# A change to a kernel

A Trainium2 kernel in raw Bass. Each change is traced through the code before it is run; then its result is given, and at the end why.

## The inputs

From the reference program:

~~~python
D_MODEL = 1024
BATCH = 1
SEQ = 256
DEPTH = 2
N_MIXERS = 2
N_HEADS = 8
HEAD_DIM = D_MODEL // N_HEADS
ATTN_WIDTH = N_HEADS * HEAD_DIM
BLOCK = 256
TOPK_BLOCKS = 3
QUERY_CHUNK = 32
CONV_WIDTH = 3
D_FF = int(math.ceil((8 * D_MODEL / 3) / 256) * 256)
N_ATTN_LAYERS = (DEPTH + 1) // 2
N_CONV_LAYERS = DEPTH // 2
EPS = 1e-6
N_A_LAYERS = DEPTH // 2
N_B_LAYERS = DEPTH - N_A_LAYERS
MIX_W = D_MODEL
MEM_LEN = 256
MEM_HEADS = 4
MEM_HEAD_DIM = 64
MEM_W = MEM_HEADS * MEM_HEAD_DIM
SEQ_MIX_W = MIX_W - MEM_W
HGRN_EXPAND = 128
HGRN_HEADS = SEQ_MIX_W // HGRN_EXPAND
HGRN_DK = HGRN_EXPAND
HGRN_DV = SEQ_MIX_W // HGRN_HEADS
HGRN_CHUNK = 64
SB_HEAD_DIM = 64
SB_HEADS = SEQ_MIX_W // SB_HEAD_DIM
SB_BLOCK = 128
A_IN_W = 4 * SEQ_MIX_W + MEM_W
B_IN_W = SEQ_MIX_W + MEM_W
N_GROUPS = 4
EXPERTS_PER_GROUP = 4
N_EXPERTS = N_GROUPS * EXPERTS_PER_GROUP
TOP_K_IN_GROUP = 2
D_EXPERT = 256
DEEPNORM_ALPHA = (2 * DEPTH) ** 0.25
DEEPNORM_BETA = (8 * DEPTH) ** -0.25
def setup_inputs(seed=0):
    out = dict(first_inputs(seed))
    for name, value in second_inputs(seed + 1).items():
        if name != "x":
            out[name + "_2"] = value
    return out
def setup_inputs(seed=0):
    import zlib
    import numpy as np
    out = dict(_drawn_inputs(seed))
    spreads = {}
    factors = {'norm_mix': 3.464,
     'norm_ffn': 4.515,
     'q_gain': 8.0,
     'k_gain': 8.0,
     'mem_2': 3.461,
     'a_gnorm_2': 8.0,
     'w_mem_kv_2': 2.999,
     'b_group_2': 8.0,
     'b_router_2': 8.0}
    for name, (base, spread) in spreads.items():
        noise = np.random.default_rng([zlib.crc32(name.encode()), seed]).standard_normal(out[name].shape)
        drawn = base * np.exp(spread * noise) if base else spread * noise
        out[name] = __import__('jax').numpy.asarray(drawn.astype(out[name].dtype))
    for name, factor in factors.items():
        out[name] = (out[name] * factor).astype(out[name].dtype)
    return out
~~~

## The kernel

This version passes the check below. Parts that the changes do not touch are left out, as marked.

~~~python
import math
from contextlib import ExitStack, contextmanager
import concourse.bass as bass
from concourse import mybir
F32 = mybir.dt.float32
F32R = mybir.dt.float32r
U8 = mybir.dt.uint8
I32 = mybir.dt.int32
ALU = mybir.AluOpType
ACT = mybir.ActivationFunctionType
AX = mybir.AxisListType
P = 128
S = 256
TT = S // P
D = 1024
KT = D // P
NC = 512
UK = 4
# ... lines 19 to 26 left out
GRP = 4
OVER = GRP - 1
NTILE = NEXP + OVER
# ... lines 30 to 38 left out
        self.sem, self.n, self.per, self.it = sem, 0, 0, None
    def value(self, ahead=0):
        return self.n + ahead if self.it is None else self.it * self.per + (self.n + ahead)
    def up(self, by=1):
        self.n += by
        return self.value()
# ... lines 45 to 73 left out
def build(nc, A, out):
    ctx = ExitStack()
    with ctx:
        def sb(name, shape, dt=F32):
            return ctx.enter_context(nc.sbuf_tensor(name, shape, dt))
        def sem(name):
            return ctx.enter_context(nc.semaphore(name))
# ... lines 81 to 86 left out
        FT = sb("features", [P, 20, S])
# ... lines 88 to 93 left out
        W = sb("scratch", [P, 41 * 256])
# ... lines 95 to 97 left out
        Z = sb("small", [P, 8 * 256])
        ah = sb("act_high", [P, 2, S], F32R)
        al = sb("act_low", [P, 2, S], F32R)
        ident = sb("ident", [P, P])
        ones = sb("ones", [P, P])
# ... lines 103 to 106 left out
        scol = sb("silu_c", [P, 8])
# ... lines 108 to 117 left out
        cring = W[:, 0:16 * 256].rearrange("p (s k n) -> p s k n", s=2, k=UK)
        accw = W[:, 16 * 256:32 * 256].rearrange("p (c n) -> p c n", n=NC)
        gb = W[:, 32 * 256:40 * 256].rearrange("p (g n) -> p g n", g=2)
        pfx = W[:, 0:6 * 256].rearrange("p (h t) -> p h t", h=HG)
        sfx = W[:, 6 * 256:12 * 256].rearrange("p (h t) -> p h t", h=HG)
        qd = W[:, 12 * 256:18 * 256].rearrange("p (h t) -> p h t", h=HG)
        kd = W[:, 18 * 256:24 * 256].rearrange("p (h t) -> p h t", h=HG)
        scD = W[:, 24 * 256:30 * 256].rearrange("p (h t) -> p h t", h=HG)
        scX = W[:, 30 * 256:33 * 256].rearrange("p (h t) -> p h t", h=HG)
        nstrict = W[:, 24 * 256:24 * 256 + 384]
        nones = W[:, 26 * 256:26 * 256 + P]
        mk = W[:, 33 * 256:37 * 256].rearrange("p (l b m) -> p l b m", l=2, b=2)
        mv = W[:, 37 * 256:41 * 256].rearrange("p (l t n) -> p l t n", l=2, t=2)
        lnv = W[:, 0:8 * 256].rearrange("p (g n) -> p g n", g=2)
        mstrict = W[:, 8 * 256:8 * 256 + 384]
        rw = W[:, 10 * 256:10 * 256 + 160].rearrange("p (k n) -> p k n", k=KT)
        rbias = W[:, 11 * 256:11 * 256 + 20]
        rt = W[:, 12 * 256:20 * 256]
# ... lines 136 to 144 left out
        rw_both = rt[:, 512:832].rearrange("p (k n) -> p k n", k=KT)
        rw_gained, rw_shifted = rw_both[:, :, 0:20], rw_both[:, :, 20:40]
        chosen_by = rt[:, 408:448].rearrange("p (t c) -> p t c", t=TT)
        uses, group_hot = chosen_by[:, :, 0:NEXP], chosen_by[:, :, NEXP:NEXP + GRP]
        least = rt[:, 2004:2020]
        in_windows = FT[:, :, :].rearrange("p (w a) t -> p w (a t)", a=4).rearrange("p w (k s) -> p w k s", s=P)
        ps = ctx.enter_context(nc.psum_tensor("ps", [P, 8, 512], F32))
        raw_loaded = [sem(f"raw_loaded{i}") for i in range(RAW)]
        cols_loaded = sem("cols_loaded")
        small_loaded = sem("small_loaded")
        masks_loaded = sem("masks_loaded")
        x_loaded = sem("x_loaded")
        ada_first = [sem(f"ada_first{i}") for i in range(6)]
        ada_loaded = [sem(f"ada_loaded{i}") for i in range(2)]
        row_loaded = sem("row_loaded")
        mem_loaded = sem("mem_loaded")
        mem_turned = sem("mem_turned")
        mem_high = sem("mem_high")
        mem_low = sem("mem_low")
        mem_stored = sem("mem_stored")
        mem_back = sem("mem_back")
        h_split = sem("h_split")
        l_split = sem("l_split")
        unit_used = sem("unit_used")
        act_step = sem("act_step")
        dve_step = sem("dve_step")
# ... lines 171 to 176 stand in the diff
        stat_ready = sem("stat_ready")
        x0_ready = sem("x0_ready")
        row0_ready = sem("row0_ready")
        xn_ready = sem("xn_ready")
        xt_ready = sem("xt_ready")
        v_ready = sem("v_ready")
# ... lines 183 to 249 left out
        scores_cleared = sem("scores_cleared")
        late_taken = sem("late_taken")
        row1_ready = sem("row1_ready")
        x0_summed = sem("x0_summed")
        x1_summed = sem("x1_summed")
# ... lines 255 to 266 stand in the diff
        def mod(which):
            return modA[:, 8 * which:8 * which + 8], modB[:, 8 * which:8 * which + 8]
        def shifted_parts(g):
            return Z[:, 512 * g:512 * g + 512].rearrange("p (k t) -> p k t", k=2)
        def ln_cols(kind, layer):
            o = C_LN + 32 * kind + 8 * layer
# ... lines 273 to 275 left out
        spare = FT[:, 16:20, :].rearrange("p k t -> p (k t)")
        def moba_wave(w):
            heads = []
            for h in (2 * w, 2 * w + 1):
                q, k, v = FT[:, h, :], FT[:, 8 + h, :], tv[:, :, h * P:(h + 1) * P]
                heads.append(dict(
                    scores=((0, P, q[:, 0:P], k[:, 0:P]), (P, 3 * P, q[:, P:S], k[:, 0:S])),
                    masked=(0, 2 * P), outs=((0, S, v[:, 0, :], 0), (P, S, v[:, 1, :], 2 * P))))
            return dict(heads=heads, w=3 * P, spans=((0, P), (P, 3 * P)), turns=((0, 0), (P, P), (2 * P, 2 * P)),
                        blk=2 * w, nb=2, rows=P, turned=[two_rows(x) for x in (W[:, 20 * 256:24 * 256], W[:, 16 * 256:20 * 256], spare, W[:, 20 * 256:24 * 256])],
                        prob=[two_rows(spare), tv[:, :, NC:2 * NC], two_rows(Z[:, 0:1024]), two_rows(Z[:, 1024:2048])][w])
        def mem_wave(l, w):
            heads = []
            for a in range(2):
                r = slice(64 * a, 64 * a + 64)
                q, k = FT[r, 18 + w, :], mk[r, l, w, :]
                v = mv[:, l, :, 128 * w + 64 * a:128 * w + 64 * a + 64]
                heads.append(dict(
                    scores=((0, S, q[:, 0:P], k), (S, 2 * S, q[:, P:S], k)), masked=(),
                    outs=((0, S, v[:, 0, :], 0), (0, S, v[:, 1, :], 2 * P))))
            places = [W[:, o * 256:o * 256 + 1024].rearrange("p (a c) -> p a c", a=2) for o in (16, 20)] if l else \
                [FT[:, 12:16, :].rearrange("p (a k) t -> p a (k t)", a=2), tv[:, :, 0:NC]]
            return dict(heads=heads, w=4 * P, spans=((0, S), (S, 2 * S)),
# ... lines 299 to 316 left out
        def sb_buf(w):
            x = FT[:, :, :].rearrange("p k t -> p (k t)")[:, 3072 + (w % 4) * 768:] if w % 4 < 2 else Z[:, (w % 4 - 2) * 1024:]
# ... lines 319 to 332 left out
        def block_decay(m):
# ... lines 334 to 336 left out
            return W[:, o:o + 1536 // m].rearrange("p (h b) -> p h b", h=HG)
# ... lines 338 to 344 left out
            return slice(3 * u, 3 * u + 3)
        def gather_bank(k):
            return ps[:, 4 + k // 2, (k % 2) * S:(k % 2 + 1) * S]
        def level_bank(l, u):
            return 4 + 2 * u
        @block.sync
# ... lines 351 to 371 stand in the diff
                u = n[0] + j
                slot = u % RAW
                if u >= RAW or hsp.it is not None:
                    sp.wait_ge(h_split, hsp.up())
                    sp.wait_ge(l_split, lsp.up())
                sp.dma_start(dst_a(raw[slot]), src_a).then_inc(raw_loaded[slot], 16)
                sp.dma_start(dst_b(raw[slot]), src_b).then_inc(raw_loaded[slot], 16)
# ... lines 379 to 384 left out
            def two_columns(wa, c0, wb, c1):
                va, vb = (w.rearrange("(k p) n -> p k n", p=P) for w in (wa, wb))
# ... lines 387 to 398 left out
            def ffn(chunks, gu, dn):
                gu(0, 0)
                n[0] += 2
                loops, rest = divmod(chunks - 1, 2)
                with looped(sp, loops, {hsp: 6, lsp: 6}) as it:
# ... lines 404 to 417 left out
            def moe(layer):
# ... lines 419 to 438 left out
                sp.wait_ge(over_ready, layer + 1)
# ... lines 440 to 451 left out
            for c in (0, 2, 1, 3, 4, 5):
                columns(A["w_qkv"][0], c * NC, NC)
                if c == 1:
                    for dst, src in ((ntri[:, :], A["k_ntri"]), (mcausal[:, :], A["k_causal"]),
                                     (levels_in, A["k_levels"])):
                        sp.dma_start(dst, src).then_inc(masks_loaded, 16)
# ... lines 458 to 468 left out
            sp.wait_ge(mem_low, 4)
            for kept, part in zip(mem_kept, (mem_h, mem_l)):
                sp.dma_start(kept, part[:, :, :].bitcast(F32)).then_inc(mem_stored, 16)
            for c0, c1 in ((4 * MIX, MIX), (MIX + FW, None), (0, None), (NC, 2 * MIX + NC), (2 * MIX, None), (3 * MIX, None)):
                if c1 is None:
                    columns(A["a_w_in_2"][0], c0, NC)
                else:
                    two_columns(A["a_w_in_2"][0], c0, A["a_w_in_2"][0], c1)
            columns(A["a_w_in_2"][0], 3 * MIX + NC, FW)
            for c in range(2):
                columns(A["w_o_2"][0], c * NC, NC)
            moe(0)
            columns(A["w_mem_kv_2"][1], 0, NC)
            w_kv, w_q = A["w_kv_shared_2"], A["b_w_in_2"][0]
            two_columns(w_q, MIX, w_kv, NC)
            columns(w_kv, 0, NC)
            columns(w_q, 0, NC)
            two_columns(w_q, NC, w_kv, MIX + NC)
            columns(w_kv, MIX, NC)
            for c in range(2):
                columns(A["w_o_2"][1], c * NC, NC)
# ... lines 490 to 492 left out
            for t in range(TT):
                sp.wait_ge(x_ready, xrd.up())
                sp.dma_start(out.rearrange("b (t p) d -> p (b t) d", p=P)[:, t, :], xs[:, t, :]).then_inc(out_done, 16)
            sp.wait_ge(out_done, 32)
        @block.gpsimd
        def _(pool):
            used = Count(ada_used)
            def ada(layer, c0, c1):
                v = A["w_ada"][layer].rearrange("(k p) n -> p k n", p=P)
                def chunk(c):
                    for q in range(2):
                        pool.wait_ge(ada_used, used.up())
                        pool.dma_start(cring[:, q, :, :], v[:, q * UK:(q + 1) * UK, bass.ds(c * NC, NC)]) \
# ... lines 506 to 511 stand in the diff
                    c0 = 5
                with looped(pool, c1 - c0, {used: 2}) as it:
                    chunk(it + c0)
            def gate_rows(layer):
                for g, c0 in enumerate((2 * D, 5 * D)):
                    pool.dma_start(gb[:, g, :], A["b_ada"][layer:layer + 1, c0:c0 + D].to_broadcast([P, D])) \
# ... lines 518 to 529 left out
            def ln_rows(kind, layer):
                pool.dma_start(lnv[:, 0, :], A[f"ln_{kind}_g_2"][layer:layer + 1, :].to_broadcast([P, D])) \
                    .then_inc(row_loaded, 16)
                pool.dma_start(lnv[:, 1, :], A[f"ln_{kind}_b_2"][layer:layer + 1, :].to_broadcast([P, D])) \
                    .then_inc(row_loaded, 16)
            def router_rows(layer):
# ... lines 536 to 539 left out
                pool.dma_start(rbias[:, 0:4], A["b_group_2"][layer:layer + 1, :].to_broadcast([P, 4])) \
                    .then_inc(row_loaded, 16)
                pool.dma_start(rbias[:, 4:20], A["b_router_2"][layer:layer + 1, :].to_broadcast([P, 16])) \
# ... lines 543 to 549 left out
            def apply_rows(turns):
                pool.wait_ge(x_ready, xrd.up())
                pool.wait_ge(xt_ready, 4 * turns - 4)
                first = {7: 1, 9: GRP + 1}
                pool.wait_ge(row_loaded, ROWS[turns])
                for t in range(TT):
                    if turns != 8:
                        pool.wait_ge(scattered, first[turns] + 2 * t)
# ... lines 558 to 563 left out
                    elif turns != 8:
                        pool.wait_ge(scattered, first[turns] + 1)
                    else:
                        pool.wait_ge(unit_used, PLAN["kv"] + 3 + 4 * t)
                    pool.tensor_tensor(xs[:, t, :], xs[:, t, :], lnv[:, 1, :], ALU.add).then_inc(ln_applied if t else pool_step, 1)
# ... lines 569 to 582 left out
        def _(act):
# ... lines 584 to 696 left out
                act.activation(xs[:, 1, :], xs[:, 1, :], ACT.Identity, bias=st[:, 7:8], scale=st[:, 5:6]).then_inc(x_ready, 1)
                act.wait_ge(x_ready, xrd.up())
            act.wait_ge(cols_loaded, 16)
            scr = Count(sc_ready)
            act.activation(scol[:, :], cols[:, C_C:C_C + 8], ACT.Exp, scale=-1.0).then_inc(sc_ready, 1)
            scr.up()
# ... lines 703 to 708 stand in the diff
            lin = [0]
            flip = [0]
            def pair(b=0, e=2):
                o = 2 * ((lin[0] + flip[0]) % 2)
                return ps[:, o + b:o + e, :]
# ... lines 714 to 717 left out
            sq, rs = Z[:, 0:1024], Z[:, 1024:2048]
# ... lines 719 to 755 left out
            def values_out(c):
                act.activation(tv[:, :, c * NC:(c + 1) * NC], pair(), ACT.Copy).then_inc(lin_evac, 1)
# ... lines 758 to 815 left out
            def ffn(ph, chunks, with_mem=False):
                def silu():
                    act.wait_ge(unit_used, used.up())
                    act.activation(Z[:, 0:512].rearrange("p (t n) -> p t n", t=2), ps[:, 0:2, 0:FW], ACT.Silu).then_inc(sil_ready, 1)
# ... lines 820 to 858 left out
            def gated_high(g):
                act.activation(hh[:, 4 * g:4 * g + 4, :], Z[:, 1024 * g:1024 * g + 1024].rearrange("p (k t) -> p k t", k=4), ACT.Copy).then_inc(hh_ready, 1)
# ... lines 861 to 897 left out
            def features(b0, nb, func, last=True, skip=0, scale=1.0):
                src = pair().rearrange("p a (b t) -> p (a b) t", t=S)[:, skip:skip + nb, :]
                act.activation(FT[:, b0:b0 + nb, :], src, func, scale=scale).then_inc(lin_evac if last else act_step, 1)
# ... lines 901 to 945 left out
            act.activation(FT[:, 6:12, :], sfx, ACT.Exp, bias=st[:, 64:65], scale=-1.0).then_inc(exp_ready, 1)
# ... lines 947 to 952 left out
            act.activation(W[:, 18 * 256:18 * 256 + 1512], W[:, 18 * 256:18 * 256 + 1512], ACT.Exp).then_inc(exp_ready, 1)
# ... lines 954 to 984 left out
            act.activation(hh[:, HG:HG + 2, :], FT[:, 18:20, :], ACT.Copy).then_inc(hh_ready, 1)
# ... lines 986 to 1029 left out
            def moe(ph, scale, shift):
# ... lines 1031 to 1057 left out
                def silu():
                    act.wait_ge(unit_used, used.up())
                    act.activation(Z[:, 0:FW], ps[:, 0, 0:FW], ACT.Silu).then_inc(sil_ready, 1)
# ... lines 1061 to 1187 left out
            for i in range(2, SBH // 2 + 3):
# ... lines 1189 to 1196 left out
                if i == 5:
                    act.activation(hh[:, HG:HG + 2, :], FT[:, 18:20, :], ACT.Copy).then_inc(hh_ready, 1)
# ... lines 1199 to 1209 left out
        def _(dve):
# ... lines 1211 to 1230 left out
            accd, usedd = Count(ada_acc), Count(ada_used)
# ... lines 1232 to 1260 left out
            dve.wait_ge(dve_step, step.up())
            dve.wait_ge(sc_ready, 1)
            dve.tensor_scalar(scol[:, :], scol[:, :], 1.0, None, ALU.add).then_inc(dve_step, 1)
            dve.wait_ge(dve_step, step.up())
            dve.reciprocal(scol[:, :], scol[:, :]).then_inc(dve_step, 1)
# ... lines 1266 to 1271 stand in the diff
                    dve.wait_ge(ada_loaded[q], 16 * (g - 3) if it is None else it * 32 + 16 * (g - 3))
                    for k in range(UK):
                        w, s = cring[:, q, k, :], scol[:, UK * q + k:UK * q + k + 1]
                        if q == k == 0:
                            i = dve.tensor_scalar(acc, w, s, None, ALU.mult)
                        else:
                            i = dve.scalar_tensor_tensor(acc, w, s, acc, ALU.mult, ALU.add)
                        i.then_inc(ada_used if k == UK - 1 else ada_acc, 1)
                        dve.wait_ge(ada_used if k == UK - 1 else ada_acc, (usedd if k == UK - 1 else accd).up())
            ft_acc = FT[:, :, :].rearrange("p (c a) t -> p c (a t)", a=2)
            def acc_of(layer, c):
                if layer == 0:
                    return ft_acc[:, c % 10, :] if c < 4 or c >= 10 else layer0_acc(c)
                return ft_acc[:, c + 2, :] if c < 8 else accw[:, c - 4, :]
            msum, mtk = Count(mod_sums), Count(mod_taken)
            def mod_cols(layer, which, bank):
                dve.wait_ge(mod_sums, msum.up())
# ... lines 1289 to 1292 left out
                dve.tensor_tensor(modB[:, o], m[:, 0:8], b[:, 0:8], ALU.add).then_inc(dve_step, 1)
                dve.wait_ge(dve_step, step.up())
                dve.tensor_tensor(modA[:, o], m[:, 8:16], b[:, 8:16], ALU.add).then_inc(dve_step, 1)
                dve.wait_ge(dve_step, step.up())
                dve.scalar_tensor_tensor(modA[:, o], modA[:, o], 1.0, gain, ALU.add, ALU.mult).then_inc(mod_taken, 1)
                dve.wait_ge(mod_taken, mtk.up())
            def mod_gate(g, bank):
                dve.wait_ge(mod_sums, msum.up())
                dve.tensor_tensor(gb[:, g, :], ps[:, bank:bank + 2, :].rearrange("p a b -> p (a b)"), gb[:, g, :], ALU.add).then_inc(mod_taken, 1)
# ... lines 1302 to 1327 left out
            def transposed_mod(scale, shift):
                for g in range(2):
                    dve.wait_ge(xt_ready, xt.up())
                    xt.up()
                    for q in range(2):
                        k = 2 * g + q
                        i = dve.tensor_scalar(Z[:, k * S:(k + 1) * S], ps[:, 4 + g, q * S:(q + 1) * S],
                                              scale[:, k:k + 1], shift[:, k:k + 1], ALU.mult, ALU.add)
# ... lines 1336 to 1340 left out
                    dve.tensor_tensor(hl[:, 2 * g:2 * g + 2, :], shifted_parts(g), hh[:, 2 * g:2 * g + 2, :].bitcast(F32),
                                      ALU.subtract).then_inc(h_ready, 1)
                    hr.up()
                for g in (2, 3):
                    low(g)
            def transposed_plain(bank=4):
# ... lines 1347 to 1368 stand in the diff
            ahead(0)
            rsr, nrm = Count(rs_ready), Count(normed)
            def qk_norm(c):
                dve.wait_ge(rs_ready, rsr.up())
                b = 4 * (0, 2, 1, 3)[c]
                f = FT[:, b:b + 4, :].rearrange("p k t -> p (k t)")
                gain = cols[:, C_KG:C_KG + 1] if c % 2 else st[:, 62:63]
                dve.scalar_tensor_tensor(f, f, gain, Z[:, 1024:2048], ALU.mult, ALU.mult).then_inc(normed, 1)
# ... lines 1377 to 1392 left out
            def probs(waves, w):
# ... lines 1394 to 1397 left out
                for t, (c0, c1) in enumerate(m["spans"]):
                    z = m["prob"][:, :, c0:c1]
                    r = st[:, 24 + 4 * b + t:28 + 4 * b:2].unsqueeze(2).to_broadcast([P, 2, c1 - c0])
# ... lines 1401 to 1452 left out
            def add_gated(g, after):
                for a in range(2):
                    for t in range(TT):
# ... lines 1456 to 1465 left out
                        dve.tensor_tensor(xs[:, t, c], xs[:, t, c], tv[:, t, c], ALU.add).then_inc(x_ready if last else x0_ready, 1)
# ... lines 1467 to 1478 left out
            def ffn(ph, chunks, weight, extra=None, first_extra=None, tail=None):
                def product(c, r=0):
                    dve.wait_ge(sil_ready, silr.up())
                    for t in range(TT):
                        sil = Z[:, t * FW:(t + 1) * FW]
                        up = ps[:, t, FW:2 * FW]
                        dve.scalar_tensor_tensor(
                            Z[:, 512 + t * FW:512 + (t + 1) * FW], sil, weight(t, c), up, ALU.mult, ALU.mult).then_inc(act_ready, 1)
# ... lines 1487 to 1544 left out
            for c in range(6):
# ... lines 1546 to 1557 left out
                if c in (2, 3):
                    f = cu[:, 4 * (c - 2):4 * (c - 1), :].rearrange("p k t -> p (k t)")
                    dve.tensor_tensor(f, f, Z[:, 1024 * (c % 2):1024 * (c % 2) + 1024], ALU.mult).then_inc(lin_taken, 1)
                    dve.wait_ge(lin_taken, ptk.up())
                    for k in range(4 * (c - 2), 4 * (c - 1)):
# ... lines 1563 to 1565 left out
                        dve.scalar_tensor_tensor(cy[:, k, 1:S], cu[:, k, 0:S - 1], w(1), cy[:, k, 1:S], ALU.mult, ALU.add).then_inc(dve_step, 1)
                        dve.wait_ge(dve_step, step.up())
                        dve.scalar_tensor_tensor(cy[:, k, 2:S], cu[:, k, 0:S - 2], w(0), cy[:, k, 2:S], ALU.mult, ALU.add).then_inc(dve_step, 1)
# ... lines 1569 to 1602 left out
            dve.scalar_tensor_tensor(sfx, f, 0.0, kd, ALU.max, ALU.add).then_inc(qk_in, 1)
            dve.wait_ge(qk_in, dkr.up())
            ahead(PLAN["a_in"] + 5)
            for m in (1, 2, 4, 8, 16, 32):
                pairs = block_decay(m).rearrange("p h (b c) -> p h b c", c=2)
                dve.tensor_tensor(block_decay(2 * m), pairs[:, :, :, 0], pairs[:, :, :, 1],
                                  ALU.add).then_inc(sums_ready if m == 32 else dve_step, 1)
# ... lines 1610 to 1632 left out
            for l in range(8):
                m = 2 ** max(l - 1, 0)
                for u in range(2):
                    hs = half_heads(u)
                    dve.wait_ge(lev_scores, levs.up())
                    if l:
                        qb, ka, nb = halves(qd[:, hs, :], m)[:, :, 1, :], halves(kk[:, hs, :], m)[:, :, 0, :], 3 * S // (2 * m)
                        dve.tensor_tensor(qb, qb, pair_decay(m, hs, 0).to_broadcast([P, nb, m]), ALU.mult).then_inc(dve_step, 1)
                        dve.wait_ge(dve_step, step.up())
                        dve.tensor_tensor(ka, ka, pair_decay(m, hs, 1).to_broadcast([P, nb, m]), ALU.mult).then_inc(dk_ready, 1)
# ... lines 1643 to 1649 left out
            dve.tensor_tensor(hl[:, HG:HG + 2, :], FT[:, 18:20, :], hh[:, HG:HG + 2, :].bitcast(F32), ALU.subtract).then_inc(ol_ready, 1)
# ... lines 1651 to 1677 left out
            def router_gain(layer):
# ... lines 1679 to 1684 left out
                if layer == 0:
                    dve.wait_ge(small_loaded, 32)
                    dve.scalar_tensor_tensor(slot_tri[:, :], ident[:, :], SLOT0, mstrict[:, 0:P], ALU.mult, ALU.add).then_inc(dve_step, 1)
                    step.up()
                    dve.tensor_tensor(join[:, :], ident[0:40, 0:20], ident[0:40, 20:40], ALU.add).then_inc(dve_step, 1)
# ... lines 1690 to 1694 left out
            def post_norm(after, last=False):
# ... lines 1696 to 1698 left out
                def quarter(t, a):
# ... lines 1700 to 1710 left out
                    dve.scalar_tensor_tensor(x, x, ALPHA, ps[:, 4 + 2 * t + a, :], ALU.mult, ALU.add).then_inc(done, 1)
                    dve.wait_ge(done, count.up())
                def quarter_stats(t, a):
                    o = 32 + 12 * t + 6 * a
                    dve.bn_stats(st[:, o:o + 6], xs[:, t, a * NC:(a + 1) * NC]).then_inc(dve_step, 1)
# ... lines 1716 to 1726 left out
                def router_terms():
                    base = rt[:, 928:948]
                    dve.wait_ge(router_shift, rsum.value(1))
                    dve.tensor_tensor(base, ps[:, 6, 20:40], rbias, ALU.add).then_inc(dve_step, 1)
# ... lines 1731 to 1754 left out
                if last:
                    dve.wait_ge(row_loaded, 368)
                    for t in range(TT):
# ... lines 1758 to 1763 left out
                        dve.scalar_tensor_tensor(x, x, st[:, 4 + t:5 + t], lnv[:, 1, :], ALU.mult, ALU.add).then_inc(x_ready, 1)
# ... lines 1765 to 1787 left out
            def sort_in():
# ... lines 1789 to 1791 left out
                for t in range(TT):
                    dve.scalar_tensor_tensor(lg[:, 20 * t:20 * t + 20], ps[:, 3, 20 * t:20 * t + 20], st[:, 4 + t:5 + t],
                                             rt[:, 960 + 20 * t:980 + 20 * t], ALU.mult, ALU.add).then_inc(dve_step, 1)
# ... lines 1795 to 1806 left out
                dve.tensor_tensor(g3(ex), g3(lg), mx.unsqueeze(2).to_broadcast([P, 10, 4]), ALU.subtract).then_inc(router_ready, 1)
# ... lines 1808 to 1818 left out
                dve.scalar_tensor_tensor(g3(negs), g3(sums[:, 2, 0:NEXP]), -4.0, group_ids[:, 24:28].unsqueeze(1).to_broadcast([P, GRP, 4]),
                                         ALU.mult, ALU.add).then_inc(dve_step, 1)
# ... lines 1821 to 1823 left out
                dve.tensor_tensor(g3(least), g3(negs), tops.unsqueeze(2).to_broadcast([P, GRP, 4]), ALU.is_equal).then_inc(dve_step, 1)
                done()
                dve.tensor_tensor(in_least, sums[:, :, 0:NEXP], least.unsqueeze(1).to_broadcast([P, 3, NEXP]), ALU.mult).then_inc(dve_step, 1)
                done()
                dve.tensor_reduce(of_least, in_least.rearrange("p r (g e) -> p r g e", e=4), AX.X, ALU.add).then_inc(dve_step, 1)
# ... lines 1829 to 1831 left out
                dve.tensor_tensor(others, others, of_least[:, TT:TT + 1, :].to_broadcast([P, TT, GRP]), ALU.add).then_inc(dve_step, 1)
# ... lines 1833 to 1835 left out
                def select(w0):
                    for t in range(TT):
                        dve.tensor_tensor(sel_r[t][:, w0 * P:(w0 + 2) * P].rearrange("p (w s) -> p w s", w=2),
                                          slots.unsqueeze(1).to_broadcast([P, 2, P]),
                                          place[:, t, w0:w0 + 2].unsqueeze(2).to_broadcast([P, 2, P]), ALU.is_equal).then_inc(sel_ready, 1)
# ... lines 1841 to 1848 left out
            def over_selection():
# ... lines 1850 to 1852 left out
                dve.tensor_scalar(over, over, -float(P), None, ALU.add).then_inc(dve_step, 1)
# ... lines 1854 to 1857 left out
            def over_start():
                many, base, last, at = rt[:, 352:356], rt[:, 360:361], rt[:, 361:362], rt[:, 468:484]
                behind, three, four = rt[:, 364:367], rt[:, 368:371], rt[:, 372:376]
                dve.tensor_reduce(many, g3(negs), AX.X, ALU.add).then_inc(dve_step, 1)
# ... lines 1862 to 1866 left out
                dve.tensor_tensor(g3(at), g3(at), many.unsqueeze(2).to_broadcast([P, GRP, 4]), ALU.mult).then_inc(dve_step, 1)
# ... lines 1868 to 1874 left out
                dve.tensor_scalar(three, group_ids[:, 28:28 + OVER], base, None, ALU.add).then_inc(dve_step, 1)
# ... lines 1876 to 1878 left out
                dve.tensor_tensor(three, three, behind, ALU.add).then_inc(dve_step, 1)
# ... lines 1880 to 1888 left out
                dve.tensor_tensor(gate, three, four[:, 0:3], ALU.add).then_inc(dve_step, 1)
# ... lines 1890 to 1893 left out
            def best_two():
# ... lines 1895 to 1899 left out
                dve.tensor_reduce(g3(beaten), pairs.rearrange("p g j i -> p g i j"), AX.X, ALU.add).then_inc(dve_step, 1)
                done()
                dve.tensor_reduce(g3(beats), pairs, AX.X, ALU.add).then_inc(dve_step, 1)
# ... lines 1903 to 1905 left out
                dve.tensor_tensor(g3(best), g3(beats), group_ids[:, 24:28].unsqueeze(1).to_broadcast([P, 10, 4]), ALU.is_gt).then_inc(dve_step, 1)
                done()
            def gates():
                sums = rt[:, 256:266]
                dve.wait_ge(exp_ready, exr.up())
                dve.tensor_reduce(sums, g3(ex), AX.X, ALU.add).then_inc(dve_step, 1)
# ... lines 1912 to 1914 left out
                dve.tensor_reduce(mx, g3(best), AX.X, ALU.add).then_inc(dve_step, 1)
# ... lines 1916 to 1921 left out
                dve.tensor_tensor(share, group_hot, by_tile(sums)[:, :, 0:1].to_broadcast([P, TT, GRP]), ALU.mult).then_inc(dve_step, 1)
# ... lines 1923 to 1925 left out
                for t in range(TT):
                    dve.tensor_tensor(g3(gate[:, t, :]), g3(best[:, 20 * t + 4:20 * t + 20]),
                                      share[:, t, :].unsqueeze(2).to_broadcast([P, 4, 4]), ALU.mult).then_inc(gates_ready if t else dve_step, 1)
                    dve.wait_ge(gates_ready if t else dve_step, (gtr if t else step).up())
            def gates_in():
# ... lines 1931 to 1933 left out
                dve.tensor_reduce(rt[:, 372:376], ps[:, 3, 128:128 + NEXP].rearrange("p (g e) -> p e g", e=4), AX.X, ALU.add).then_inc(dve_step, 1)
# ... lines 1935 to 2007 left out
            def sb_soft(w):
# ... lines 2009 to 2011 left out
                dve.scalar_tensor_tensor(nb, sb_scores(w), 0.0, nb, ALU.max, ALU.add).then_inc(dve_step, 1)
# ... lines 2013 to 2016 left out
            def sb_logs(w):
                dve.wait_ge(rest_ready, rr.up())
                dve.scalar_tensor_tensor(sb_buf(w), sb_scores(w), 0.0, nstrict.unsqueeze(1).to_broadcast([P, 2, 384]),
                                         ALU.min, ALU.add).then_inc(la_ready, 1)
# ... lines 2021 to 2033 left out
            for i in range(2, SBH // 2 + 3):
# ... lines 2035 to 2040 left out
                if i == 6:
                    dve.wait_ge(hh_ready, hhr.up())
                    dve.tensor_tensor(hl[:, HG:HG + 2, :], FT[:, 18:20, :], hh[:, HG:HG + 2, :].bitcast(F32), ALU.subtract).then_inc(ol_ready, 1)
# ... lines 2044 to 2049 left out
        def _(pe):
# ... lines 2051 to 2118 left out
            def turn_halves(fill):
                for t in range(TT):
                    pe.wait_ge(xn_ready, xn.up())
                    for g in (0, 2, 1, 3):
                        for k in range(2):
                            c = (2 * g + k) * P
                            i = pe.transpose(ps[:, 4 + g, k * S + t * P:k * S + (t + 1) * P], tv[:, t, c:c + P], ident[:, :])
# ... lines 2126 to 2128 left out
                    if t == 0:
                        keep_busy(fill, 0)
            usedd, msum, mtk = Count(ada_used), Count(mod_sums), Count(mod_taken)
            ft_acc = FT[:, :, :].rearrange("p (c a) t -> p c (a t)", a=2)
            def keep_busy(count, bank):
                for _ in range(count):
                    pe.matmul(ps[:, bank, 0:P], ones[:, :], ident[:, :], start=True, stop=True)
            def acc_of(layer, c):
                if layer == 0:
                    return ft_acc[:, c % 10, :] if c < 4 or c >= 10 else layer0_acc(c)
                return ft_acc[:, c + 2, :] if c < 8 else accw[:, c - 4, :]
            def mod_cols(layer, which, bank, cs=range(4)):
                for c in cs:
                    for q in range(4):
                        width = P if bank == 3 else 1
                        i = pe.matmul(ps[:, bank, 4 * c + q:4 * c + q + width], acc_of(layer, 6 * which + c)[:, q * P:(q + 1) * P],
                                      ones[:, 0:width], start=True, stop=True)
                if c == 3:
                    i.then_inc(mod_sums, 1)
                    msum.up()
            def mod_gate(layer, g, bank):
                for c in range(2):
# ... lines 2151 to 2183 stand in the diff
            sqs, rsr = Count(sq_sum), Count(rs_ready)
            def square_sums():
                for a in range(2):
                    i = pe.matmul(ps[:, 4 + a, :], ones[:, :], Z[:, a * 512:(a + 1) * 512], start=True, stop=True)
                i.then_inc(sq_sum, 1)
                sqs.up()
# ... lines 2190 to 2192 left out
            def scores(waves, banks, w):
                for a, m in enumerate(waves[w]["heads"]):
                    bank = score_banks(w, banks)[:, a, :]
                    for c0, c1, x, y in m["scores"]:
                        i = pe.matmul(bank[:, c0:c1], x, y, start=True, stop=not m["masked"], skip_group_check=True)
                        if m["masked"]:
                            i = pe.matmul(bank[:, c1 - P:c1], ident[:, :], mcausal[:, :], start=False, stop=True,
                                          skip_group_check=True)
                i.then_inc(s_ready, 1)
                sr.up()
            def mem_scores(l, evacuated):
                pe.wait_ge(lin_evac, evacuated)
                for w in range(2):
                    for a, m in enumerate(MEM[l][w]["heads"]):
                        for c0, c1, x, y in m["scores"]:
                            i = pe.matmul(ps[:, 4 + 2 * w + a, c0:c1], x, y, start=True, stop=True, skip_group_check=True)
# ... lines 2209 to 2211 left out
            def mem_turns(l, w):
                pe.wait_ge(p_ready, pr.up())
                for a in range(2):
                    for x, y in MEM[l][w]["turns"]:
                        i = pe.transpose(ps[:, 4 + 2 * w + a, y:y + P], MEM[l][w]["prob"][:, a, x:x + P], ident[:, :])
# ... lines 2217 to 2313 left out
            pe.wait_ge(ada_used, usedd.up(4))
# ... lines 2315 to 2329 left out
            pe.wait_ge(ada_used, usedd.up(8))
# ... lines 2331 to 2417 left out
            def ffn_gate(layer):
                pe.wait_ge(ada_used, usedd.up(4))
                mod_gate(layer, 1, 0)
            ffn("ffn0", NFF, before_last=lambda: ffn_gate(0))
            pe.wait_ge(ada_used, usedd.up(8))
# ... lines 2423 to 2426 left out
            for c in range(6):
                if c == 1:
                    pe.wait_ge(ada_used, usedd.up(4))
                    mod_gate(1, 0, 4)
                if c == 2:
                    pe.wait_ge(ada_used, usedd.up(4))
                elif c == 3:
                    pe.wait_ge(ada_used, usedd.up(4))
# ... lines 2435 to 2447 left out
            def mem_block(q, b, pair):
# ... lines 2449 to 2451 left out
                for k in range(UK):
                    m_h, m_l, w_h, w_l = mem_h[:, UK * q + k, :], mem_l[:, UK * q + k, :], wh[u][:, k, :], wl[u][:, k, :]
                    first, last = q == k == 0 and b % 2 == 0, q == 1 and k == UK - 1
# ... lines 2455 to 2590 left out
            def router():
# ... lines 2592 to 2603 left out
                for t in range(TT):
                    i = pe.matmul(ps[:, 3, 20 * t:20 * t + 20], router_out[:, t * P:(t + 1) * P], join[:, :], start=True, stop=True,
                                  skip_group_check=True)
# ... lines 2607 to 2612 left out
            def moe():
# ... lines 2614 to 2644 left out
                def other_windows():
                    pe.wait_ge(gather_taken, gtk.up(KT - 2))
# ... lines 2647 to 2667 left out
                def sel_turn():
                    pe.wait_ge(gather_taken, gtk.up(KT))
# ... lines 2670 to 2703 left out
                def down(c):
                    first, last = c % GRP == 0, c % GRP == GRP - 1 or c == NTILE - 1
# ... lines 2706 to 2784 left out
            def sb_outs(w):
# ... lines 2786 to 2788 left out
                for a in range(2):
# ... lines 2790 to 2792 left out
                    j = pe.matmul(o[:, P:S], tv[:, 1, 64 * h:64 * h + 64], nb[:, S:S + P], start=False, stop=True,
                                  skip_group_check=True)
# ... lines 2795 to 2862 left out
~~~

## The check

Each version is built for the chip and then run in the instruction-level simulator with its race detector on. The run must end, and the outputs must be finite and agree with the reference within bounds. A version can fail by a data race, a semaphore race, a deadlock, NaN or inf, wrong values, a read of memory that it has not written, or a refusal by the build. The simulator fills memory that was never written with NaN and refuses most reads of bytes that still belong to an earlier tile. The race detector takes semaphore waits and drains, with what follows from them, as order. Queue order serves between TensorE's matmuls and transposes, except in the row-tile case below; on another engine it does not order a compute instruction's write after an earlier compute instruction's read, whatever the distance. It also counts as data races, when nothing orders them, two engines on one PSUM bank and 32-partition quadrant, reads included; two matmuls from different row tiles of one tiling mode into one bank and quadrant; and two Pool instructions in which different Q7 cores both read or both write the same 16 partitions, the cores being counted from each operand's start partition. A wait on an engine's compute instruction covers its earlier compute instructions. Most reads of SBUF or PSUM bytes last written under another tensor's name are refused, padding included.

## Change 1, to the kernel above

~~~diff
--- before.py
+++ after.py
@@ -171,6 +171,9 @@
         ada_used = sem("ada_used")
         ada_acc = sem("ada_acc")
         sc_ready = sem("sc_ready")
+        wide_ready = sem("wide_ready")
+        mod_rows_low = sem("mod_rows_low")
+        mod_rows_high = sem("mod_rows_high")
         mod_sums = sem("mod_sums")
         mod_taken = sem("mod_taken")
         root_ready = sem("root_ready")
@@ -255,12 +258,11 @@
         mem_kept = [nc.dram_tensor(f"mem_kept_{name}", [P, KT, S], F32, kind="Internal").ap() for name in ("high", "low")]
         block = ctx.enter_context(nc.Block())
         used_until = PLAN["end"]
-        first_halves = [cring[:, 0, :, :], cring[:, 1, :, :],
-                        W[:, 16 * 256:24 * 256].rearrange("p (k n) -> p k n", k=UK),
-                        W[:, 24 * 256:32 * 256].rearrange("p (k n) -> p k n", k=UK),
-                        Z[:, :].rearrange("p (k n) -> p k n", k=UK),
-                        FT[:, 8:16, :].rearrange("p (k a) t -> p k (a t)", k=UK),
-                        cring[:, 0, :, :], cring[:, 1, :, :]]
+        first_rows = [cring[:, 0, :, :].rearrange("p k n -> p (k n)"), cring[:, 1, :, :].rearrange("p k n -> p (k n)"),
+                      W[:, 16 * 256:24 * 256], W[:, 24 * 256:32 * 256], Z[:, :], FT[:, 8:16, :].rearrange("p k t -> p (k t)"),
+                      FT[:, 0:8, :].rearrange("p k t -> p (k t)"), cring[:, 1, :, :].rearrange("p k n -> p (k n)")]
+        silu_wide = W[:, 32 * 256:33 * 256].rearrange("p (k m) -> p k m", k=KT)
+        mod_rows = FT[:, 0:2, :].rearrange("p a t -> p (a t)")
         levels_in = FT[:, 16:20, :].rearrange("p a t -> p (a t)")
         def layer0_acc(c):
             return accw[:, c - 4 if c < 6 else c - 2, :]
@@ -351,21 +353,18 @@
         def _(sp):
             xr = A["x"].rearrange("b (t p) d -> p (b t) d", p=P)
             wa = A["w_ada"][0].rearrange("(k p) n -> p k n", p=P)
-            def first_ada(h):
-                c, q = divmod(h, 2)
-                sp.dma_start(first_halves[h], wa[:, q * UK:(q + 1) * UK, c * NC:(c + 1) * NC]) \
-                    .then_inc(ada_first[h % 6], 16)
+            def first_ada(k):
+                sp.dma_start(first_rows[k], wa[:, k, 0:4 * NC]).then_inc(ada_first[k % 6], 16)
             sp.dma_start(cols[:, :], A["cols"]).then_inc(cols_loaded, 16)
             first_ada(0)
             first_ada(1)
             sp.dma_start(xs[:, :, :], xr).then_inc(x_loaded, 16)
             for dst, src in ((ident[:, :], A["k_ident"]), (ones[:, :], A["k_ones"])):
                 sp.dma_start(dst, src).then_inc(small_loaded, 16)
-            for h in range(2, 6):
-                first_ada(h)
-            for h in range(6, 8):
-                sp.wait_ge(ada_used, h - 5)
-                first_ada(h)
+            for k in range(2, 7):
+                first_ada(k)
+            sp.wait_ge(ada_used, 1)
+            first_ada(7)
             hsp, lsp = Count(h_split), Count(l_split)
             n = [0]
             def load(src_a, src_b, dst_a, dst_b, j=0):
@@ -506,6 +505,7 @@
                             .then_inc(ada_loaded[q], 16)
                 if layer == c0 == 0:
                     used.n = 5
+                    pool.wait_ge(ada_used, 7)
                     chunk(4)
                     pool.wait_ge(unit_used, PLAN["qkv"] + 1)
                     gate_rows(0)
@@ -703,6 +703,8 @@
             act.wait_ge(x_loaded, 16)
             act.wait_ge(dve_step, 2)
             rms_stats(True)
+            act.wait_ge(ada_used, 7)
+            act.activation(mod_rows[:, 0:256], ps[:, 2, 0:256], ACT.Copy).then_inc(mod_rows_low, 1)
             ahead(-2)
             transposed_mod(*mod(0), 1)
             ahead(0)
@@ -1266,6 +1268,7 @@
             dve.wait_ge(dve_step, step.up())
             dve.tensor_tensor(scol[:, :], scol[:, :], cols[:, C_C:C_C + 8], ALU.mult).then_inc(dve_step, 1)
             dve.wait_ge(dve_step, step.up())
+            dve.tensor_copy(silu_wide, scol[:, :].unsqueeze(2).to_broadcast([P, KT, 32])).then_inc(wide_ready, 1)
             def ada(layer, c, acc, it=None, parts=(0, 1)):
                 g = 12 * layer + c
                 for q in parts:
@@ -1347,22 +1350,10 @@
                 for g in range(4):
                     low(g, bank)
                 xt.n += 4
-            def first_ada(h):
-                acc = acc_of(0, h // 2)
-                dve.wait_ge(ada_first[h % 6], 32 if h >= 6 else 16)
-                for k in range(UK):
-                    w, s = first_halves[h][:, k, :], scol[:, UK * (h % 2) + k:UK * (h % 2) + k + 1]
-                    if k == 0 and h in (0, 2, 4, 6):
-                        i = dve.tensor_scalar(acc, w, s, None, ALU.mult)
-                    else:
-                        i = dve.scalar_tensor_tensor(acc, w, s, acc, ALU.mult, ALU.add)
-                    i.then_inc(ada_used if k == UK - 1 else ada_acc, 1)
-                    dve.wait_ge(ada_used if k == UK - 1 else ada_acc, (usedd if k == UK - 1 else accd).up())
-            for h in (0, 1, 2):
-                first_ada(h)
+            usedd.up(7)
             rms_apply()
-            for h in (4, 5, 6, 7):
-                first_ada(h)
+            dve.wait_ge(ada_used, 7)
+            dve.tensor_copy(mod_rows[:, 256:512], ps[:, 2, 256:512]).then_inc(mod_rows_high, 1)
             ahead(-2)
             mod_cols(0, 0, 3)
             transposed_mod(*mod(0))
@@ -2151,33 +2142,32 @@
                     i = pe.matmul(ps[:, bank + c, :], ones[:, :], acc_of(layer, 6 * g + 4 + c), start=True, stop=True)
                 i.then_inc(mod_sums, 1)
                 msum.up()
-            def first_cols(c, q, first):
-                return ps[:, 3, 4 * c + q:4 * c + q + 1], dict(start=first, stop=False, skip_group_check=True)
-            def first_sums(c):
-                for q in range(4):
-                    o, flags = first_cols(c, q, c == q == 0)
-                    i = pe.matmul(o, acc_of(0, c)[:, q * P:(q + 1) * P], ones[:, 0:1], **flags)
-                return i
-            def first_direct(c):
-                h = 2 * c + 1
-                pe.wait_ge(ada_first[h % 6], 32 if h >= 6 else 16)
-                for q in range(4):
-                    for k in range(UK):
-                        o, flags = first_cols(c, q, False)
-                        i = pe.matmul(o, first_halves[h][:, k, q * P:(q + 1) * P], scol[:, UK + k:UK + k + 1], **flags)
-                return i
+            def first_products(k):
+                pe.wait_ge(ada_first[k % 6], 32 if k >= 6 else 16)
+                for c in range(4):
+                    i = pe.matmul(ps[32 * c:32 * c + 32, 2, :], silu_wide[:, k, :], first_rows[k][:, c * NC:(c + 1) * NC],
+                                  start=k == 0, stop=k == KT - 1, skip_group_check=True)
+                if k:
+                    i.then_inc(ada_used, 1)
+                    usedd.up()
             pe.wait_ge(small_loaded, 32)
-            pe.wait_ge(ada_used, usedd.up(2))
-            first_sums(0)
-            first_direct(1)
-            pe.wait_ge(ada_used, usedd.up())
-            first_sums(1)
+            pe.wait_ge(wide_ready, 1)
+            for k in range(4):
+                first_products(k)
+                keep_busy(4, 0)
             pe.wait_ge(xn_ready, xn.up())
             transposes(tv)
-            pe.wait_ge(ada_used, usedd.up(2))
-            first_sums(2)
-            pe.wait_ge(ada_used, usedd.up(2))
-            first_sums(3).then_inc(mod_sums, 1)
+            for k in range(4, KT):
+                first_products(k)
+                keep_busy(3, 0)
+            for q in range(4):
+                if q == 0:
+                    pe.wait_ge(mod_rows_low, 1)
+                if q == 2:
+                    pe.wait_ge(mod_rows_high, 1)
+                i = pe.matmul(ps[:, 3, 0:16].rearrange("p (c q) -> p q c", q=4)[:, q, :], mod_rows[:, q * P:(q + 1) * P], ident[:, 0:P:32],
+                              start=q == 0, stop=q == 3, skip_group_check=True)
+            i.then_inc(mod_sums, 1)
             msum.up()
             keep_busy(10, 0)
             pe.wait_ge(mod_taken, mtk.up())
~~~

### Trace

1. The hunks in order.
   - Semaphores `wide_ready`, `mod_rows_low` and `mod_rows_high` are added.
   - `first_halves` becomes `first_rows`: cring 0, cring 1, W 16-24, W 24-32, Z, FT 8:16, FT 0:8, cring 1. `silu_wide` is W block 32; `mod_rows` is FT 0:2.
   - SP loads one k-row of 2048 columns per DMA. k = 0..6 go without a wait, then k = 7 after `ada_used >= 1`.
   - Pool adds `wait_ge(ada_used, 7)` before `chunk(4)`.
   - ACT copies `ps[:, 2, 0:256]` into `mod_rows[:, 0:256]`.
   - DVE writes `silu_wide`, drops its own `first_ada`, and copies `ps[:, 2, 256:512]` into `mod_rows[:, 256:512]`.
   - PE accumulates into bank 2 in four column tiles, then turns the rows into bank 3 columns 0:16.

2. Sizes and shapes. `wa[:, k, 0:4 * NC]` is [128, 2048]. Each place holds 8 blocks of 256, which is 2048 floats. `silu_wide` is 8 × 32 = 256 floats, one block. In `first_products`, lhsT is [128, 32], rhs is [128, 512] and the output is 32 partitions by 512 fp32, exactly one bank. Start partitions 0, 32, 64 and 96 are legal column tiles with a common row tile, so these matmuls do not meet the row-tile ban.

3. Does accumulation in bank 2 hold? `start=k == 0` runs once per quadrant. The Trainium skill's PSUM page makes the zero region the bank times the quadrants written, so tile c = 1's start leaves tile 0's bits alone. k = 1..7 add. `keep_busy` targets bank 0 and `transposes` is not aimed at bank 2 by any printed line. The sums are sound.

4. Is the turn right? `mod_rows[:, q*P:(q+1)*P]` as lhsT and `ident[:, 0:P:32]` as rhs give out[m, c] = mod_rows[32c, 128q + m]. It lands at column 4c + q, the layout the removed `first_cols` used. For q = 0 the start clears bank 3; q = 1..3 hit clear bits in disjoint columns and overwrite. `mod_sums` rises once, matched by `msum.up()`. Values agree.

5. Counts on `ada_used`. PE increments for k = 1..7, giving 7. DVE does `usedd.up(7)`, and PE counts 7 as well. Pool starts at `used.n = 5` and waits 6 and 7 in `chunk(4)`, besides the added 7. Formerly DVE ran h = 0, 1, 2, 4, 5, 6, 7, also 7. `ada_acc` loses increments and `accd` loses the same ups. Later thresholds stand.

6. Buffer reuse. k = 7 overwrites cring 1 after `ada_used >= 1`, which is PE's last k = 1 matmul, so the old reader is done. `mod_rows` overlaps `first_rows[6]`; both copies wait for 7, past k = 6's matmuls. The W 16-32 accumulators receive later chunks only after Pool's wait for 7. `gb` overlaps `silu_wide`, and `gate_rows(0)` waits on `unit_used` at `PLAN["qkv"] + 1`, long after. `silu_wide` is written by DVE after the `dve_step` wait on `scol`, and PE waits `wide_ready`. No stale or unwritten bytes here.

7. Who increments `ada_first[0]`? `first_ada(k)` uses `ada_first[k % 6]`, so k = 0 and k = 6 share it. PE waits `32 if k >= 6 else 16`: 16 for k = 0, 32 for k = 6. SP issues `first_ada(0)`, `first_ada(1)`, x, ident, ones, then `for k in range(2, 7): first_ada(k)`. No wait sits between DMA 0 and DMA 6. The old loop put `sp.wait_ge(ada_used, h - 5)` before h = 6, and `ada_used >= 1` implied h = 0 had landed and been waited for. That wait now precedes only k = 7.

8. Can something else order DMA 6 behind PE's wait for 16? SP executes no other printed wait in that stretch; its destination FT 0:8 needs none. Both DMAs run from the SP queue, but the Trainium skill's DMA page says completion is not FIFO per issuing engine, and that two DMAs in flight on one semaphore can fill each other's counts. So on `ada_first[0]` alone, DMA 0 at 15 increments and DMA 6 at 1 also make the value 16. Taken alone, the wait of 16 can be met by different increments, and DMA 6's increments are unordered with it. This is likely a semaphore race; what PE's earlier wait on `small_loaded` proves of DMA 0 is not traced here.

9. Is the same true of k = 7 on `ada_first[1]`? SP's `wait_ge(ada_used, 1)` is met only after PE passed its wait of 16 on that semaphore. That pair is ordered. The wait of 32 for k = 6 asks for both totals, so it is sound too.

10. Readers of bank 2. ACT: `act.wait_ge(ada_used, 7)` then a read of `ps[:, 2, 0:256]` on all partitions. DVE: `dve.wait_ge(ada_used, 7)` then a read of `ps[:, 2, 256:512]` on all partitions. Both are released by the same increment. Neither waits for `mod_rows_low` or `mod_rows_high`; only PE does, later. Disjoint columns do not help: the Trainium skill's PSUM page counts collisions per bank and quadrant, reads against reads included. The check counts that as a data race. This is a fault independent of hidden lines, since the copies stand directly after their waits.

11. Deadlock? PE needs `wide_ready`, DMA 0..3, then `xn_ready` from the DVE's `rms_apply`, which precedes DVE's wait for 7. DMA 7 needs only k = 1. ACT's wait for 7 follows `rms_stats(True)`, the statistics feeding `rms_apply`. No cycle appears.

12. Weighing. Arithmetic, extents and counts hold. One ordering fault remains, and a suspected second. The shared `ada_first[0]` comes first: it concerns PE's very first weight wait, and DMA 6 is unordered with it on every schedule. The ACT/DVE reads of bank 2 come only after all eight products; a detector that trusts same-queue DMA order would report that data race instead. The forecast is a failure, most likely the semaphore race, with the bank conflict as the close alternative.

Verdict before the run: it fails with a semaphore race (chance of passing: 3 in 100).

### Result

The version failed with a data race.

~~~text
PsumBankConflict: PSUM bank conflict (core 0): Activation READ(ps) and the earlier DVE READ(ps) both use PSUM bank 2, partitions 0-31, and nothing orders them: the earlier instruction is DVE instruction #51 and engine Activation is only synchronized with DVE instructions through #50.
Prior Instruction I-3005 : DVE TensorCopy wait:S[ada_used]>=7 out=[dt.float32@features_set+256:[[5120, 128], [1, 256]]] in=[dt.float32@ps_set+1280:[[4096, 128], [1, 256]]]  update:S[mod_rows_high]++1
Current Instruction I-1259 : ACT Activation wait:S[ada_used]>=7 out=[dt.float32@features_set:[[5120, 128], [1, 256]]] in=[dt.float32@ps_set+1024:[[4096, 128], [1, 256]], 0, 1, 0] func=ActivationFunctionType.Copy  update:S[mod_rows_low]++1
~~~

## Trying a fix

Step 10 found it: ACT I-1259 and DVE I-3005 (#51; ACT is synchronized through #50) read bank 2 after `ada_used>=7`. DVE must also wait for `mod_rows_low`, which reuses a semaphore. Step 8's shared `ada_first[0]` is changed too: DMA 6 goes behind SP's wait.

~~~diff
--- before.py
+++ after.py
@@ -362,8 +362,9 @@
             for dst, src in ((ident[:, :], A["k_ident"]), (ones[:, :], A["k_ones"])):
                 sp.dma_start(dst, src).then_inc(small_loaded, 16)
-            for k in range(2, 7):
+            for k in range(2, 6):
                 first_ada(k)
             sp.wait_ge(ada_used, 1)
-            first_ada(7)
+            for k in range(6, 8):
+                first_ada(k)
             hsp, lsp = Count(h_split), Count(l_split)
             n = [0]
@@ -1354,4 +1355,5 @@
             rms_apply()
             dve.wait_ge(ada_used, 7)
+            dve.wait_ge(mod_rows_low, 1)
             dve.tensor_copy(mod_rows[:, 256:512], ps[:, 2, 256:512]).then_inc(mod_rows_high, 1)
             ahead(-2)
~~~

ACT's read now completes before DVE's starts, and PE still waits for both copies before it goes on. `ada_used >= 1` follows PE's wait on `ada_first[0]`, so DMA 6 cannot fill that count. No total changes. ACT's copy needs nothing later from DVE, and k = 1 needs neither late DMA, so no cycle appears. The remaining risk is a second fault in left-out lines that the first report hid. Chance of passing: 80 in 100.

The patched version passed the check.

The run confirms that ordering DVE's copy behind ACT's clears the bank conflict, though the patched version was not run on a chip. It cures the fault and gives up the overlap of the two copies. The SP hunk restores order on `ada_first[0]`; no run tested it alone, and DMA 6 now waits for `ada_used >= 1`. A seventh `ada_first` semaphore for DMA 6 was another way.

## Why change 1 failed

The deciding rule is that two engines need an order on one bank and 32-partition quadrant, reads included. It comes from the check's text. Before the change the sums went straight into bank 3, and DVE read them after `mod_sums`; no copy of bank 2 stood there. A chip is exposed too: the Trainium skill's PSUM page measures `PSUM_COLLISION`, status 1004 and mostly wrong data when ScalarE and VectorE reads overlap.

The trace in hindsight. Step 10 found the exact pair and rule. Step 12 went wrong: "The shared `ada_first[0]` comes first". It ranked a hazard that the run did not report above a conflict that the check's text names outright. Step 12 itself named the alternative and then set it aside.

The hazard of steps 7 and 8 did not show in this run. DMA 6's increments were not ordered after PE's wait of 16, but PE had already waited for `small_loaded >= 32`, on two DMAs that SP issued after DMA 0. The message is silent about it, although PE's k = 0 wait precedes the seventh `ada_used` increment. Whether the checker would report it with only the bank conflict mended was not run.

To carry over. When a change splits the evacuation of one PSUM bank between ACT and DVE and both touch the same 32-partition quadrant, check that waits, direct or through other engines, put one reader's access behind the other's; disjoint columns and a common wait on the producer do not order them. When one fault is certain and another depends on how the checker treats shared DMA counts, check first whether the waiting engine's earlier waits already prove the counted DMA.
